# A change to a kernel

A Trainium2 kernel in Tile. Each change is traced through the code before it is run; then its result is given, and at the end why.

## The inputs

From the reference program:

~~~python
D_MODEL = 1024
BATCH = 1
SEQ = 128
DEPTH = 2
DEC_BATCH = 1
DEC_SEQ = 1024
PAST_LEN = 128
GRID_W = 64
N_MIXERS = 2
N_A = (DEPTH + 1) // 2
N_B = DEPTH // 2
HG_HEADS = 8
HG_DK = D_MODEL // HG_HEADS
HG_DV = D_MODEL // HG_HEADS
SCAN_CHUNK = 64
MIX_CHUNK = 128
ROWS_PER_CHUNK = MIX_CHUNK // GRID_W
CM_GROUPS = 8
CM_GROUP_W = D_MODEL // CM_GROUPS
D_FF = 4 * D_MODEL
N_MOD = 6
EPS = 1e-6
kernel_name = "hybrid_hgrn2_chunkmlp_diffusion_step"
_first_inputs = setup_inputs
_narrow_inputs = setup_inputs
~~~

The reference program's inputs, by name, type and shape:

~~~text
x_prompt: float32 [1, 128, 1024]
x_sample: float32 [1, 1024, 1024]
state_hgrn: float32 [1, 1, 2, 8, 128, 128]
c: float32 [1, 1024]
c_ctx: float32 [1024]
ada_w: float32 [2, 1024, 6144]
ada_b: float32 [2, 6144]
norm_mix_g: float32 [2, 1024]
norm_mlp_g: float32 [2, 1024]
mlp_w1: float32 [2, 1024, 4096]
mlp_w2: float32 [2, 4096, 1024]
hgrn_w_in: float32 [1, 1024, 5120]
hgrn_lb_logits: float32 [2, 2, 1024]
hgrn_onorm_g: float32 [1, 8, 128]
hgrn_w_out: float32 [1, 1024, 1024]
cm_w_in: float32 [1, 1024, 2048]
cm_ln_g: float32 [1, 1024]
cm_ln_b: float32 [1, 1024]
cm_w_s: float32 [1, 8, 128, 128]
cm_b_s: float32 [1, 8, 128]
cm_w_out: float32 [1, 1024, 1024]
final_norm_g: float32 [1024]
~~~

## The kernel

This version passes the check below. Parts that the changes do not touch are left out, as marked.

~~~python
from contextlib import ExitStack
import concourse.bass as bass
import concourse.tile as tile
from concourse import mybir
from concourse._compat import with_exitstack
F32 = mybir.dt.float32
F32R = mybir.dt.float32r
U8 = mybir.dt.uint8
AF = mybir.ActivationFunctionType
ALU = mybir.AluOpType
PSUM = bass.MemoryType.PSUM
EPS = 1e-6
T = 1152
NC = 9
TB = 384
NTB = 3
KD = 8
V_NORM_MIX = 0
V_NORM_MLP = 16
V_FINAL = 32
V_LN_G = 40
V_LN_B = 48
V_ONORM = 56
V_LOGIT = 64
V_COND = 96
V_ADA_B = 112
V_COLS = 208
def cut(t, off, dims):
    a = t[:]
    return bass.AP(a.tensor, a.offset + off, [list(a.ap[0])] + [list(d) for d in dims])
@with_exitstack
def kernel_body(
# ... lines 33 to 43 left out
    w1: bass.AP,
    w2: bass.AP,
    cw_u: bass.AP,
    cw_v: bass.AP,
# ... lines 48 to 53 left out
    yT: bass.AP,
    new_state: bass.AP,
):
    nc = tc.nc
    const = ctx.enter_context(tc.tile_pool(name="const", bufs=1))
    big = ctx.enter_context(tc.tile_pool(name="big", bufs=1))
    wpool = ctx.enter_context(tc.tile_pool(name="wpool", bufs=2))
    scr = ctx.enter_context(tc.tile_pool(name="scr", bufs=4))
    psum = ctx.enter_context(tc.tile_pool(name="psum", bufs=4, space=PSUM))
    vec_sb = const.tile([128, V_COLS], F32, name="vec_sb")
    nc.sync.dma_start(out=vec_sb, in_=vecs)
    id_sb = const.tile([128, 128], F32, name="id_sb")
    sel_sb = const.tile([128, 6], F32, name="sel_sb")
    pick = const.tile([128, 4], F32R, name="pick")
    mask_sb = const.tile([128, 5, 32], U8, name="mask_sb")
    ones_d = const.tile([128, 128], F32, name="ones_d")
    ones_h = const.tile([128, 128], F32, name="ones_h")
    eps_sb = const.tile([128, 1], F32, name="eps_sb")
    sc32 = const.tile([128, KD, 32], F32, name="sc32")
    sgc = const.tile([128, KD, 2], F32, name="sgc")
    mod = const.tile([128, 2, 48, 2], F32, name="mod")
    amod = const.tile([128, 4, KD, 2], F32, name="amod")
    lb = const.tile([128, 16], F32, name="lb")
    oml = const.tile([128, 16], F32, name="oml")
    lbm = const.tile([128, 16], F32, name="lbm")
    nc.vector.memset(ones_d, 1.0 / 1024.0)
    nc.vector.memset(ones_h, 1.0 / 128.0)
    nc.vector.memset(eps_sb, EPS)
    nc.vector.memset(sc32, 0.0)
    conds = vec_sb[:, V_COND:V_COND + 16].rearrange("p (k c) -> p k c", c=2)
    nc.scalar.activation(sgc, conds, AF.Sigmoid)
    nc.vector.tensor_tensor(out=sc32[:, :, 0:2], in0=conds, in1=sgc, op=ALU.mult)
    xtiles = {}
    def alloc_x():
        for k in range(KD):
            t = big.tile([128, T], F32, tag="X", name=f"x{k}", bufs=KD)
            xtiles[k] = t
    def ptile(name):
        return big.tile([128, TB], F32R, tag="P", name=name, bufs=48)
    def stile(name, n=TB):
        return scr.tile([128, n], F32, tag="s", name=name)
    def zps(name):
        return psum.tile([128, TB], F32, tag="z", name=name)
    def gps(name):
        return psum.tile([128, TB], F32, tag="g", name=name, bufs=3)
    def ranges(j):
        return [(0, 128, 0), (128, TB, 1)] if j == 0 else [(0, TB, 1)]
    def tbs(j):
        return slice(j * TB, (j + 1) * TB)
    specs = []
    for h in range(8):
        for sect in (3, 0, 1, 2, 4) if h == 0 else (4, 3, 0, 1, 2):
            specs.append((w_in[sect * 8 + h], [KD, 128], nc.gpsimd))
    for part in range(2):
        for p in range(4):
            specs.append((w_out[part, p], [2, 4, 128], nc.vector if part == 0 else nc.gpsimd))
    def mlp_specs(l):
        for b in range(8):
            for n in range(4):
                specs.append((w1[l, 4 * b + n], [KD, 128], nc.gpsimd if b == 0 else nc.vector))
            for p in range(4):
                specs.append((w2[l, b, p], [2, 4, 128], nc.gpsimd if b == 7 else nc.vector))
    mlp_specs(0)
    for half in range(2):
        for kp in range(4):
            specs.append((cw_v[half, kp], [2, 512], nc.gpsimd if half == 0 else nc.vector))
    for g in range(8):
        specs.append((cw_u[g], [KD, 128], nc.vector))
    for n in range(8):
        specs.append((cw_out[n], [KD, 128], nc.vector if n < 4 else nc.gpsimd))
    mlp_specs(1)
    wextra = []
# ... lines 126 to 129 left out
    def w_load():
        i = wstate["load"]
        if i >= len(specs):
            return
        src, shape, _ = specs[i]
        raw = wpool.tile([128] + shape, F32, tag="raw", name="wraw", bufs=2)
        nc.sync.dma_start(out=raw, in_=src)
        raws[i] = raw
        wstate["load"] += 1
    def w_split(dst=None):
        i = wstate["split"]
        if i >= len(specs):
            return
        if wstate["load"] <= i:
            w_load()
        _, shape, eng = specs[i]
        if dst:
            pool = None
        elif wextra:
            wrot[0] = (wrot[0] + 1) % 4
            pool, sfx = (wextra[0], "x") if wrot[0] < 2 else (wpool, "")
        else:
            pool, sfx = wpool, ""
        raw = raws.pop(i)
        if dst:
            hi, lo = dst
        else:
            hi = pool.tile([128] + shape, F32R, tag="wh" + sfx, name="whi")
            lo = pool.tile([128] + shape, F32R, tag="wl" + sfx, name="wlo")
        nc.scalar.activation(hi, raw, AF.Copy)
        eng.tensor_tensor(out=lo, in0=raw, in1=hi.bitcast(F32), op=ALU.subtract)
        whl[i] = (hi, lo)
        wstate["split"] += 1
        while wstate["load"] < min(len(specs), wstate["split"] + (2 if wextra else 1)):
            w_load()
    def w_next():
        i = wstate["use"]
        wstate["use"] += 1
        while wstate["split"] <= i:
            w_split()
        return whl.pop(i)
    def w_ahead(depth=None):
        d = depth if depth is not None else (3 if wextra else 1)
        n = 0
        while wstate["split"] < wstate["use"] + d and n < 2:
            w_split()
            n += 1
    def mm3(ps, wh, wl, act, n, k0=0, k1=None):
        for k in range(k0, n if k1 is None else k1):
            ah, al = act(k)
            nc.tensor.matmul(ps, wh(k), ah, start=(k == 0), stop=False)
            nc.tensor.matmul(ps, wh(k), al, start=False, stop=False)
            nc.tensor.matmul(ps, wl(k), ah, start=False, stop=(k == n - 1))
    def mm_k(ps, w, act):
        mm3(ps, lambda k: w[0][:, k, :], lambda k: w[1][:, k, :], act, KD)
    def mm_p(ps, w, n2, act):
        mm3(ps, lambda k: w[0][:, n2, k, :], lambda k: w[1][:, n2, k, :], act, 4)
    def split(dst_h, dst_l, src, eng):
        nc.scalar.activation(dst_h, src, AF.Copy)
        eng.tensor_tensor(out=dst_l, in0=src, in1=dst_h.bitcast(F32), op=ALU.subtract)
    def ada_vec(l, s0, per, load, bc_tile, part, junk_tile):
        n = 48 - s0
        todo = [(qt, g) for qt in range(4) for g in range(n // per)]
        ahead = [load(*t) for t in todo[:2 // per or 1]]
        bc = None
        for i, (qt, g) in enumerate(todo):
            if g == 0:
                bc = bc_tile()
                for hf in range(2):
                    row = stile("row", 256)
                    nc.sync.dma_start(out=row, in_=crow[qt, hf].to_broadcast([128, 256]))
                    b = bc[:, hf * 256:(hf + 1) * 256]
                    yield
                    nc.scalar.activation(b, row, AF.Sigmoid)
                    nc.vector.tensor_tensor(out=b, in0=b, in1=row, op=ALU.mult)
            raw = ahead.pop(0)
            for p in range(per):
                if p % 2 == 0:
                    yield
                s = s0 + per * g + p
                for c in range(2):
                    acc = mod[:, l, s, c:c + 1] if qt == 0 else part[:, s - s0, c:c + 1]
                    nc.vector.scalar_tensor_tensor(out=junk_tile(), in0=raw[:, p], scalar=1.0,
                                                   in1=bc[:, c * 256:(c + 1) * 256],
                                                   op0=ALU.mult, op1=ALU.mult, accum_out=acc)
            j = i + (2 // per or 1)
            if j < len(todo):
                ahead.append(load(*todo[j]))
            if g == n // per - 1:
                c0 = V_ADA_B + 48 * l + s0
                add = part if qt else vec_sb[:, c0:c0 + n].unsqueeze(2).to_broadcast([128, n, 2])
                nc.vector.tensor_tensor(out=mod[:, l, s0:], in0=mod[:, l, s0:], in1=add, op=ALU.add)
    def ada_vec0(junk_tile):
        def load(qt, g):
            raw = wpool.tile([128, 4, 256], F32, tag="raw", name="adav", bufs=2)
            nc.sync.dma_start(out=raw, in_=ada_w0[qt, g])
            return raw
        def bc_tile():
            return psum.tile([128, 512], F32, tag="n", name="bc", bufs=1)
        return ada_vec(0, 16, 4, load, bc_tile, mod[:, 1, 16:, :], junk_tile)
    def ada_vec1(pool):
        part = pool.tile([128, 48, 2], F32, name="part")
        def load(qt, s):
            raw = pool.tile([128, 1, 256], F32, tag="ada", name="adav", bufs=2)
            nc.sync.dma_start(out=raw, in_=ada_w1[qt, s])
            return raw
        def bc_tile():
            return pool.tile([128, 512], F32, tag="bc", name="bc", bufs=1)
        def junk_tile():
            return psum.tile([128, 256], F32, tag="g", name="junk", bufs=3)
        return ada_vec(1, 0, 1, load, bc_tile, part, junk_tile)
    def make_a(i, k0=0, k1=KD):
        l, sub = divmod(i, 2)
        sc = mod[:, l, 24 * sub + 8 + k0:24 * sub + 8 + k1, :]
        g0 = (V_NORM_MIX if sub == 0 else V_NORM_MLP) + 8 * l
        g = vec_sb[:, g0 + k0:g0 + k1].unsqueeze(2).to_broadcast([128, k1 - k0, 2])
        nc.vector.scalar_tensor_tensor(out=amod[:, i, k0:k1], in0=sc, scalar=1.0, in1=g, op0=ALU.add, op1=ALU.mult)
    accs = {}
    sq_pool = [scr, "s", 4]
    def sq_step(j, k, eng=None):
        xs = xtiles[k][:, tbs(j)]
        if j not in accs:
            acc = scr.tile([128, TB], F32, tag="acc", name="acc", bufs=1)
            nc.scalar.activation(acc, xs, AF.Square)
            accs[j] = acc
        else:
            p, tag, n = sq_pool
            sq = p.tile([128, TB], F32, tag=tag, name="sq", bufs=n)
            nc.scalar.activation(sq, xs, AF.Square)
            (eng or (nc.vector if k == 7 else nc.gpsimd)).tensor_tensor(out=accs[j], in0=accs[j], in1=sq, op=ALU.add)
    rstds = {}
    def rms_fin(j, pool=None):
        ss = psum.tile([128, TB], F32, tag="n", name="ss", bufs=1)
        nc.tensor.matmul(ss, ones_d, accs.pop(j), start=True, stop=True)
        r = (pool or scr).tile([128, TB], F32, tag="rstd", name="rstd", bufs=1)
        nc.scalar.activation(r, ss, AF.Sqrt, bias=eps_sb[:, 0:1])
        nc.vector.reciprocal(r, r)
        rstds[j] = r
    H = {}
    def norm_a(i, j, k):
        l, sub = divmod(i, 2)
        r = rstds[j]
        if k == KD - 1:
            rstds.pop(j)
        t = stile("nt")
        hh = ptile("hh")
        for a, b, c in ranges(j):
            sl = slice(j * TB + a, j * TB + b)
            av = amod[:, i, k, c:c + 1]
            bv = mod[:, l, 24 * sub + k, c:c + 1]
            nc.vector.scalar_tensor_tensor(out=t[:, a:b], in0=xtiles[k][:, sl], scalar=av, in1=r[:, a:b],
                                           op0=ALU.mult, op1=ALU.mult)
            nc.scalar.activation(hh[:, a:b], t[:, a:b], AF.Identity, bias=bv)
        return t, hh
    def norm_b(i, j, k, t, hh):
        l, sub = divmod(i, 2)
        hl = ptile("hl")
        for a, b, c in ranges(j):
            bv = mod[:, l, 24 * sub + k, c:c + 1]
            nc.vector.scalar_tensor_tensor(out=hl[:, a:b], in0=t[:, a:b], scalar=bv,
                                           in1=hh[:, a:b].bitcast(F32), op0=ALU.add, op1=ALU.subtract)
        H[k, j] = (hh, hl)
    def norm_gen(i, j, fin=True, k0=0, k1=KD):
        if fin:
            rms_fin(j)
            yield
        last = None
        for k in range(k0, k1):
            cur = norm_a(i, j, k)
            if last:
                norm_b(i, j, k - 1, *last)
                yield
            last = cur
        norm_b(i, j, k1 - 1, *last)
        yield
    def drain(g):
        for _ in g:
            pass
    def step(g):
        next(g, None)
    def hact(j):
        return lambda k: H[k, j]
    def resid(l, m, n, j, ps):
        for a, b, c in ranges(j):
            xs = xtiles[n][:, j * TB + a:j * TB + b]
            g = mod[:, l, 8 * m + n, c:c + 1]
            nc.vector.scalar_tensor_tensor(out=xs, in0=ps[:, a:b], scalar=g, in1=xs, op0=ALU.mult, op1=ALU.add)
    def qstep(queue):
        while queue:
            try:
                next(queue[0])
                return True
            except StopIteration:
                queue.pop(0)
        return False
    def qdrain(queue):
        while qstep(queue):
            pass
    def idle():
        return iter(())
    def first_groups(body, pend):
        ws = [w_next()]
        for j in range(NTB):
            for i in range(3):
                if j == 0 and i > 0:
                    ws.append(w_next())
                if i == 0 and j < 2:
                    while len(pend) > 2 - j:
                        qstep(pend)
                body(i, ws[i], j)
                if j == 2 and i > 0:
                    w_split()
                for _ in range(3):
                    qstep(pend)
                if j == 1 and i == 2:
                    qdrain(pend)
    def tail_groups(bodies, make_norm, per_step, lag, per_w):
        queue = []
        for j in range(NTB):
            for n, body in enumerate(bodies):
                if j and n == lag:
                    queue.append(make_norm(j - 1))
                body(j)
                for _ in range(per_step):
                    qstep(queue)
                if j == 0 and n < per_w:
                    w_ahead()
                if j == NTB - 1 and n >= per_w and n % per_w == 0:
                    w_split()
        queue.append(make_norm(NTB - 1))
        return queue
    with tc.manual_schedule():
        l0 = vec_sb[:, V_LOGIT:V_LOGIT + 16]
        l1 = vec_sb[:, V_LOGIT + 16:V_LOGIT + 32]
        nc.vector.tensor_tensor(out=lbm, in0=l0, in1=l1, op=ALU.max)
        nc.vector.tensor_tensor(out=lb, in0=l0, in1=lbm, op=ALU.subtract)
        nc.vector.tensor_tensor(out=oml, in0=l1, in1=lbm, op=ALU.subtract)
        nc.scalar.activation(lb, lb, AF.Exp)
        nc.scalar.activation(oml, oml, AF.Exp)
        nc.vector.tensor_tensor(out=oml, in0=oml, in1=lb, op=ALU.add)
        nc.vector.reciprocal(lbm, oml)
        nc.vector.tensor_tensor(out=lb, in0=lb, in1=lbm, op=ALU.mult)
        nc.vector.tensor_scalar(out=oml, in0=lb, scalar1=-1.0, scalar2=1.0, op0=ALU.mult, op1=ALU.add)
        alloc_x()
        nc.sync.dma_start(out=sel_sb, in_=sel)
        nc.vector.tensor_copy(pick, sel_sb[:, 2:6])
        for k in range(KD):
            nc.sync.dma_start(out=xtiles[k][:, tbs(0)], in_=xT[k, :, tbs(0)])
        zp0 = {}
        with tc.tile_pool(name="start", bufs=14, reuse_waits="tile") as sp:
            araw = {}
            def a_load(q):
                for kp in range(4):
                    raw = sp.tile([128, 2, 512], F32, tag="ada", name="adar")
                    nc.sync.dma_start(out=raw, in_=ada_w[q, kp])
                    araw[q, kp] = raw
            def a_mm(q):
                ps = psum.tile([128, 512], F32, tag="g", name="adaps", bufs=3)
                for kk in range(KD):
                    g = kk % 4
                    nc.tensor.matmul(ps[32 * g:32 * g + 32, :], sc32[:, kk, :], araw[q, kk // 2][:, kk % 2, :],
                                     start=(kk < 4), stop=(kk >= 4))
                sbs = []
                for hf in range(2):
                    sb = stile("adas", 256)
                    nc.scalar.activation(sb, ps[:, hf * 256:(hf + 1) * 256], AF.Copy)
                    sbs.append(sb)
                return sbs
            def a_mod(q, sbs):
                pt = psum.tile([128, 4, 2], F32, tag="g", name="adapt", bufs=3)
                for i in range(4):
                    nc.tensor.matmul(pt[:, i, :], sbs[i // 2][:, (i % 2) * 128:(i % 2 + 1) * 128], sel_sb[:, 0:2],
                                     start=True, stop=True)
                for hf in range(2):
                    s = 8 * (1 - hf) + 2 * q
                    c0 = V_ADA_B + s
                    nc.vector.tensor_tensor(out=mod[:, 0, s:s + 2, :], in0=pt[:, 2 * hf:2 * hf + 2, :],
                                            in1=vec_sb[:, c0:c0 + 2].unsqueeze(2).to_broadcast([128, 2, 2]), op=ALU.add)
                make_a(0, 2 * q, 2 * q + 2)
            def loads(j):
                for k in range(KD):
                    nc.sync.dma_start(out=xtiles[k][:, tbs(j)], in_=xT[k, :, tbs(j)])
            def squares(j, eng):
                for k in range(KD):
                    sq_step(j, k, eng)
            def norms(j, k0, k1):
                drain(norm_gen(0, j, False, k0, k1))
            w0s = {}
            def z0(sect, j, k0, k1):
                if (sect, j) not in zp0:
                    zp0[sect, j] = zps("zps")
                w = w0s[sect]
                mm3(zp0[sect, j], lambda k: w[0][:, k, :], lambda k: w[1][:, k, :], hact(j), KD, k0, k1)
            a_load(0)
            w_load()
            a_load(1)
            loads(1)
            w_load()
            a_load(2)
            squares(0, nc.vector)
            rms_fin(0, sp)
            sbs = a_mm(0)
            a_load(3)
            nc.sync.dma_start(out=id_sb, in_=ident)
            loads(2)
            a_mod(0, sbs)
            w0s[3] = w_next()
            norms(0, 0, 2)
            z0(3, 0, 0, 2)
            a_mod(1, a_mm(1))
            norms(0, 2, 4)
            z0(3, 0, 2, 4)
            squares(1, nc.vector)
            w0s[0] = w_next()
            rms_fin(1)
            z0(0, 0, 0, 4)
            a_mod(2, a_mm(2))
            norms(0, 4, 6)
            z0(3, 0, 4, 6)
            z0(0, 0, 4, 6)
            norms(1, 0, 4)
            z0(3, 1, 0, 4)
            sbs = a_mm(3)
            z0(0, 1, 0, 4)
            a_mod(3, sbs)
            norms(0, 6, 8)
            z0(3, 0, 6, 8)
            z0(0, 0, 6, 8)
        for k, _ in enumerate(norm_gen(0, 1, False, 4, 8)):
            sq_step(2, 2 * k, nc.vector)
            sq_step(2, 2 * k + 1, nc.vector)
        def start_norms():
            for _ in norm_gen(0, 2):
                yield
            mk = stile("mk", 160)
            nc.sync.dma_start(out=mk, in_=masks)
            nc.vector.tensor_copy(mask_sb.rearrange("p l t -> p (l t)"), mk)
            yield
        pend0 = start_norms()
        OG = {}
        ogt = {}
        with tc.tile_pool(name="gla", bufs=1, reuse_waits="tile") as gla:
            def z_groups(h):
                st = {}
                def silu(dst):
                    def f(j, ps):
                        s = stile("sig")
                        nc.scalar.activation(s, ps, AF.Sigmoid)
                        nc.vector.tensor_tensor(out=dst[:, tbs(j)], in0=ps, in1=s, op=ALU.mult)
                    return f
                def vtok(vt):
                    def f(j, ps):
                        s = stile("vT")
                        nc.scalar.activation(s, ps, AF.Copy)
                        return lambda: vtr(vt, j, s)
                    return f
                def vtr(vt, j, s):
                    tp = gps("vtp")
                    for c in range(3):
                        nc.tensor.transpose(tp[:, c * 128:(c + 1) * 128], s[:, c * 128:(c + 1) * 128], id_sb)
                    nc.scalar.activation(vt[:, 3 * j:3 * j + 3, :], tp.rearrange("p (c v) -> p c v", v=128), AF.Copy)
                def gate(F, d):
                    def f(j, ps):
                        Fs = F[:, d, tbs(j)]
                        nc.scalar.activation(Fs, ps, AF.Sigmoid)
                        nc.gpsimd.tensor_scalar(out=Fs, in0=Fs, scalar1=oml[:, 8 * d + h:8 * d + h + 1],
                                                scalar2=lb[:, 8 * d + h:8 * d + h + 1], op0=ALU.mult, op1=ALU.add)
                    return f
                evs = {}
                def begin(sect):
                    if h == 0 and sect in w0s:
                        w = w0s[sect]
                    elif h == 0 and sect == 1:
                        t = gla.tile([128, 2, T], F32R, tag="K", name="w2")
                        w_split([t[:, i, 0:1024].rearrange("p (k n) -> p k n", n=128) for i in range(2)])
                        w = w_next()
                    else:
                        w = w_next()
                    if sect == 4:
                        og = big.tile([128, T], F32, tag="X", name=f"og{h}", bufs=KD)
                        ogt[h] = og
                        st["og"] = og
                        ev = silu(og)
                    elif sect == 3:
                        st["v"] = gla.tile([128, NC, 128], F32, tag="vtok", name="vtok", bufs=2)
                        ev = vtok(st["v"])
                    elif sect == 0:
                        st["q"] = gla.tile([128, T], F32, tag="q", name="q")
                        ev = silu(st["q"])
                    else:
                        if sect == 1:
                            st["F"] = gla.tile([128, 2, T], F32, tag="F", name="F")
                        ev = gate(st["F"], sect - 1)
                    evs[sect] = (w, ev)
                seq = [(sect, j) for sect in (4, 3, 0, 1, 2) for j in range(NTB)]
                if h == 0:
                    seq = [(3, 0), (0, 0), (3, 1), (0, 1), (1, 0), (1, 1), (3, 2), (0, 2), (1, 2)]
                    seq += [(sect, j) for sect in (2, 4) for j in range(NTB)]
                post = None
                for sect, j in seq:
                    if sect not in evs:
                        begin(sect)
                    w, ev = evs[sect]
                    if h == 0 and (sect, j) in zp0:
                        ps = zp0[sect, j]
                        if j == 1:
                            z0(sect, 1, 4, 8)
                    else:
                        ps = zps("zps")
                        mm_k(ps, w, hact(j))
                    if post:
                        post()
                    post = ev(j, ps)
                    if (sect in (2, 4) or sect == 0 and j == 2) if h == 0 else j == 0:
                        w_ahead()
                    yield st
                if post:
                    post()
            order = [(0, 0), (1, 2), (0, 1), (1, 1), (0, 2), (1, 0)]
            def gla_gen(h, st):
                q, F, vt, og = st["q"], st["F"], st["v"], st["og"]
                K = gla.tile([128, 2, T], F32, tag="K", name="K")
                Q = gla.tile([128, 2, T], F32, tag="Q", name="Q")
                A = gla.tile([128, NC, 128], F32, tag="A", name="A")
                A32 = gla.tile([128, NC, 32], F32, tag="A32", name="A32")
                spare[:] = [cut(A, 0, [[1, 256]]), cut(A32, 0, [[1, 256]])]
                TT = gla.tile([128, T + T // 2], F32, tag="TT", name="TT")
                for j in range(NTB):
                    nc.gpsimd.tensor_scalar(out=K[:, :, tbs(j)], in0=F[:, :, tbs(j)], scalar1=-1.0, scalar2=1.0,
                                            op0=ALU.mult, op1=ALU.add)
                ks = gla.tile([128, T], F32, tag="km", name="ks", bufs=2)
# ... lines 561 to 563 left out
                def kmix(hh):
                    return cut(K, 0, [[2 * hh, T // (2 * hh)], [T + hh, 2], [1, hh]])
                def kview(km, hh):
                    return km.rearrange("p (b two i) -> p b two i", two=2, i=hh)
                def blocks(name, lhs, cs, m, rhs):
                    ps = psum.tile([128, len(cs), m], F32, tag="g", name=name, bufs=3)
                    for i, c in enumerate(cs):
                        for b in range(128 // m):
                            t0 = c * 128 + m * b
                            nc.tensor.matmul(ps[m * b:m * b + m, i, :], lhs[:, t0:t0 + m], rhs(c, b),
                                             start=True, stop=True)
                    return ps
                def spread(ps, cs, m):
                    for b in range(128 // m):
                        nc.scalar.activation(A[m * b:m * b + m, cs, m * (b ^ 1):m * (b ^ 1) + m],
                                             ps[m * b:m * b + m], AF.Copy)
                km = gla.tile([128, T], F32, tag="km", name="km", bufs=2)
                nc.scalar.activation(kview(km, 1), kmix(1), AF.Copy)
                yield
                yield
                ps = blocks("aps", ks, range(NC), 32, lambda c, b: q[:, c * 128 + 32 * b:c * 128 + 32 * b + 32])
                nc.scalar.activation(A32, ps, AF.Copy)
                yield
                Tcur, t0c = F, 0
                hh = 1
                for lev in range(7):
# ... lines 590 to 595 left out
                    else:
                        pss = [blocks("lps", km, cs, hh, lambda c, b: Q[:, 1 - b % 2, c * 128 + hh * (b ^ 1):
                                                                        c * 128 + hh * (b ^ 1) + hh])
                               for cs in ([range(NC)] if lev == 5 else [range(5), range(5, NC)])]
                    nc.gpsimd.tensor_tensor(out=cut(Tn, t0n, [[1, n]]), in0=cut(Tcur, t0c, [[2, n]]),
                                            in1=cut(Tcur, t0c + 1, [[2, n]]), op=ALU.mult)
                    nc.vector.tensor_tensor(out=kmix(hh), in0=kview(km, hh),
                                            in1=cut(Tcur, t0c + 1, [[2, nb], [n - 1, 2], [0, hh]]), op=ALU.mult)
                    if lev < 6:
                        km = gla.tile([128, T], F32, tag="km", name="km", bufs=2)
                        nc.scalar.activation(kview(km, 2 * hh), kmix(2 * hh), AF.Copy)
                    q0 = cut(Q, 0, [[2 * hh, nb], [1, hh]])
                    q1 = cut(Q, T + hh, [[2 * hh, nb], [1, hh]])
                    nc.vector.tensor_tensor(out=q0, in0=q0, in1=cut(Tcur, t0c + n + 1, [[2, nb], [0, hh]]), op=ALU.mult)
                    nc.vector.tensor_tensor(out=q1, in0=q1, in1=cut(Tcur, t0c, [[2, nb], [0, hh]]), op=ALU.mult)
                    if lev < 5:
                        nc.vector.copy_predicated(A32, mask_sb[:, lev:lev + 1, :].to_broadcast([128, NC, 32]), pss[0])
                    elif lev == 5:
                        spread(pss[0], slice(0, NC), 32)
                        for b in range(4):
                            nc.scalar.activation(A[32 * b:32 * b + 32, :, 32 * b:32 * b + 32],
                                                 A32[32 * b:32 * b + 32], AF.Copy)
                    else:
                        spread(pss[0], slice(0, 5), 64)
                        spread(pss[1], slice(5, NC), 64)
                    Tcur, t0c = Tn, t0n
                    hh *= 2
                    yield
                S = []
                for d in range(2):
                    Sd = gla.tile([128, 8, 128], F32, tag="km", name=f"S{d}", bufs=2)
                    S.append(Sd)
                    nc.sync.dma_start(out=Sd[:, 0 if d == 0 else 7, :], in_=state[d, h])
                for part in range(2):
                    for d, j in order[3 * part:3 * part + 3]:
                        tp = gps("ktp")
                        for c in range(3):
                            t0 = (3 * j + c) * 128
                            nc.tensor.transpose(tp[:, c * 128:(c + 1) * 128], K[:, d, t0:t0 + 128], id_sb)
                        nc.scalar.activation(K[:, d, tbs(j)], tp, AF.Copy)
                    yield
                for part in range(2):
                    for d, j in order[3 * part:3 * part + 3]:
# ... lines 639 to 641 left out
                        for c in cs:
                            nc.tensor.matmul(ups[:, (c % 3) * 128:(c % 3 + 1) * 128], K[:, d, c * 128:(c + 1) * 128],
                                             vt[:, c, :], start=True, stop=True)
                        for c in cs:
# ... lines 646 to 677 left out
                ss = psum.tile([128, n4], F32, tag="g", name="oss", bufs=3)
# ... lines 679 to 684 left out
                rh = scr.tile([128, n4], F32R, tag="s", name="rh")
                rl = scr.tile([128, n4], F32R, tag="s", name="rl")
# ... lines 687 to 689 left out
                for b in range(4):
                    rp = psum.tile([128, n4], F32, tag="g", name="orp", bufs=3)
# ... lines 692 to 698 left out
            def split_og(h, j):
                oh = ptile("oh")
                ol = ptile("ol")
                split(oh, ol, ogt[h][:, tbs(j)], nc.vector if h % 2 else nc.gpsimd)
                OG[h, j] = (oh, ol)
            def out_group(part, w, np_, n2, j):
                ps = zps("wops")
                mm_p(ps, w, n2, lambda k: OG[4 * part + k, j])
                resid(0, 2, 2 * np_ + n2, j, ps)
# ... lines 708 to 756 left out
        rest = ctx.enter_context(tc.tile_pool(name="rest", bufs=2, reuse_waits="tile"))
# ... lines 758 to 764 left out
        def wo_body(np_, n2):
            def f(j):
                if np_ not in ws:
                    ws[np_] = w_next()
                out_group(1, ws[np_], np_, n2, j)
                sq_step(j, 2 * np_ + n2)
            return f
        pend = tail_groups([wo_body(p, n2) for p in range(4) for n2 in range(2)], lambda j: norm_gen(1, j), 1, 3, 2)
        def mlp(l, pend, make_norm, yp, ada):
            hid = {}
            def a_body(n, w, j):
                ps = zps("aps1")
                mm_k(ps, w, hact(j))
                rl = stile("rl")
                nc.scalar.activation(rl, ps, AF.Relu)
                sq = stile("sqh")
                nc.scalar.activation(sq, rl, AF.Square)
                hh = yp.tile([128, TB], F32R, tag="Y", name="hidh")
                hl = yp.tile([128, TB], F32R, tag="Y", name="hidl")
                split(hh, hl, sq, nc.vector)
                hid[n % 4, j] = (hh, hl)
            def b_body(w, np_, n2, j):
                ps = zps("bps")
                mm_p(ps, w, n2, lambda k: hid[k, j])
                resid(l, 5, 2 * np_ + n2, j, ps)
# ... lines 790 to 814 left out
                    def t_body(np_, n2):
                        def f(j):
                            if np_ not in ws:
                                ws[np_] = w_next()
                            b_body(ws[np_], np_, n2, j)
                            sq_step(j, 2 * np_ + n2)
                        return f
# ... lines 822 to 826 left out
        with tc.tile_pool(name="y0", bufs=24, reuse_waits="tile") as yp:
            with tc.tile_pool(name="adap", bufs=1, reuse_waits="tile") as ap:
                pend = mlp(0, pend, lambda j: norm_gen(2, j), yp, ada_vec1(ap))
        def gmlp(gm, pend):
            v = gm.tile([128, NC, 1024], F32, name="v")
            while len(pend) > 2:
                qstep(pend)
            s_load(gm, 0)
            for half in range(2):
                ws = [w_next()]
                for c in range(NC):
                    j, o = divmod(c, 3)
                    ps = psum.tile([128, 512], F32, tag="z", name="vps")
                    for k in range(KD):
                        if len(ws) <= k // 2:
                            ws.append(w_next())
                        wh, wl = ws[k // 2]
                        ah = H[k, j][0][:, o * 128:(o + 1) * 128]
                        al = H[k, j][1][:, o * 128:(o + 1) * 128]
                        nc.tensor.matmul(ps, ah, wh[:, k % 2, :], start=(k == 0), stop=False)
                        nc.tensor.matmul(ps, ah, wl[:, k % 2, :], start=False, stop=False)
                        nc.tensor.matmul(ps, al, wh[:, k % 2, :], start=False, stop=(k == KD - 1))
                        if c == NC - 1 and k % 2 == 1 and k < KD - 1:
                            w_split()
                    nc.scalar.activation(v[:, c, half * 512:(half + 1) * 512], ps, AF.Gelu_apprx_tanh)
                    if half == 0 and c < 6:
                        for _ in range(4):
                            qstep(pend)
                        if c == 2:
                            while len(pend) > 1:
                                qstep(pend)
                        if c == 5:
                            qdrain(pend)
                    if half == 1 and o == 2:
                        ln(gm, v, j)
            return v
        def ln(gm, v, j):
            mv = gm.tile([128, 3, 2], F32, tag="mv", name="mv", bufs=1)
            for i in range(3):
                bs = gm.tile([128, 2, 6], F32, tag="bs", name="bs", bufs=1)
# ... lines 867 to 869 left out
            rs = gm.tile([128, 3], F32, tag="lnr", name="lnr", bufs=1)
            nc.scalar.activation(rs, mv[:, :, 1], AF.Sqrt, bias=eps_sb[:, 0:1])
            nc.vector.reciprocal(rs, rs)
            for i in range(3):
                vc = v[:, 3 * j + i, :]
# ... lines 875 to 877 left out
        def s_load(gm, g):
            wsg = gm.tile([128, 128], F32, tag="wsg", name="wsg", bufs=2)
            nc.sync.dma_start(out=wsg, in_=w_s[g])
            bsg = gm.tile([128, 128], F32, tag="bsg", name="bsg", bufs=2)
            nc.sync.dma_start(out=bsg, in_=b_s[g:g + 1, :].to_broadcast([128, 128]))
            sw[g] = (wsg, bsg)
        def gmlp2(gm, v):
            US = {}
            c3 = "p (c t) -> p c t"
            def spatial(g, j, u, wsg, bias):
                sp = gps("sps")
                for c in range(3):
                    nc.tensor.matmul(sp[:, c * 128:(c + 1) * 128], v[:, 3 * j + c, g * 128:(g + 1) * 128], wsg,
                                     start=True, stop=True)
                s = stile("s")
                nc.vector.scalar_tensor_tensor(out=s.rearrange(c3, t=128), in0=sp.rearrange(c3, t=128),
                                               scalar=vec_sb[:, V_LN_G + g:V_LN_G + g + 1],
                                               in1=bias.unsqueeze(1).to_broadcast([128, 3, 128]),
                                               op0=ALU.mult, op1=ALU.add)
                us = v[:, 3 * j:3 * j + 3, g * 128:(g + 1) * 128]
                nc.vector.tensor_tensor(out=us, in0=s.rearrange(c3, t=128), in1=u.rearrange(c3, t=128), op=ALU.mult)
            def us_split(g, j):
                uh = ptile("uh")
                ul = ptile("ul")
                src = v[:, 3 * j:3 * j + 3, g * 128:(g + 1) * 128]
                nc.scalar.activation(uh.rearrange(c3, t=128), src, AF.Copy)
                eng = nc.gpsimd if g % 4 == 3 else nc.vector
                eng.tensor_tensor(out=ul.rearrange(c3, t=128), in0=src, in1=uh.bitcast(F32).rearrange(c3, t=128),
                                  op=ALU.subtract)
                US[g, j] = (uh, ul)
            for g in range(8):
                w = w_next()
                wsg, bias = sw.pop(g)
                bsg = bias
                if g + 1 < 8:
                    s_load(gm, g + 1)
                for j in range(NTB):
# ... lines 915 to 918 left out
                    if j == 0:
                        w_ahead()
                        rps = psum.tile([128, 128], F32, tag="g", name="rowsum", bufs=3)
                        nc.tensor.matmul(rps, ones_h, wsg, start=True, stop=True)
                        nc.vector.scalar_tensor_tensor(out=bias, in0=rps, scalar=lnb[:, g:g + 1],
                                                       in1=bsg, op0=ALU.mult, op1=ALU.add)
                    spatial(g, j, u, wsg, bias)
                    if g == 7:
                        for gg in range(8):
                            us_split(gg, j)
            def o_body(n, w, j):
                ps = zps("cops")
                mm_k(ps, w, lambda k: US[k, j])
                resid(1, 2, n, j, ps)
            for n in range(4):
                w = w_next()
                for j in range(NTB):
                    o_body(n, w, j)
                    if j == 0:
                        w_ahead()
                    if j == 1:
                        sq_step(0, n)
            ws = {}
            def t_body(i):
                def f(j):
                    if i not in ws:
                        ws[i] = w_next()
                    o_body(4 + i, ws[i], j)
                    if j > 0:
                        sq_step(j, i)
                    sq_step(j, 4 + i)
                return f
            return tail_groups([t_body(i) for i in range(4)], lambda j: norm_gen(3, j), 2, 1, 1)
        lnb = const.tile([128, KD], F32, name="lnb")
        nc.vector.tensor_scalar(out=lnb, in0=vec_sb[:, V_LN_B:V_LN_B + 8], scalar1=128.0, scalar2=None, op0=ALU.mult)
        with tc.tile_pool(name="gm", bufs=1, reuse_waits="tile") as gm:
            v = gmlp(gm, pend)
            pend = gmlp2(gm, v)
        def final_gen(j):
            rms_fin(j)
            yield
            r = rstds.pop(j)
            for k in range(KD):
                y = stile("y")
                nc.vector.scalar_tensor_tensor(out=y, in0=xtiles[k][:, tbs(j)],
                                               scalar=vec_sb[:, V_FINAL + k:V_FINAL + k + 1], in1=r,
                                               op0=ALU.mult, op1=ALU.mult)
                nc.sync.dma_start(out=yT[k, :, tbs(j)], in_=y)
                yield
        with tc.tile_pool(name="y1", bufs=24, reuse_waits="tile") as yp:
            qdrain(mlp(1, pend, final_gen, yp, idle()))
def _layout(i):
    import numpy as np
    def f(a):
        return np.ascontiguousarray(a)
    def cols(a):
        return a.reshape(-1, 128).T
    out = {}
    x = np.concatenate([i["x_prompt"][0], i["x_sample"][0]], axis=0)
    out["xT"] = f(x.T.reshape(KD, 128, T))
    cond = np.stack([cols(i["c_ctx"]), cols(i["c"][0])], axis=2).reshape(128, 16)
    out["vecs"] = f(np.concatenate([
# ... lines 981 to 991 left out
    out["w1"] = f(i["mlp_w1"].reshape(2, 8, 128, 32, 128).transpose(0, 3, 2, 1, 4))
    out["w2"] = f(i["mlp_w2"].reshape(2, 8, 4, 128, 4, 2, 128).transpose(0, 1, 4, 3, 5, 2, 6))
    cw = i["cm_w_in"][0]
    out["cw_u"] = f(cw[:, :1024].reshape(8, 128, 8, 128).transpose(2, 1, 0, 3))
# ... lines 996 to 1004 left out
    out["sel"] = sel
    s = np.arange(128)[:, None, None] % 32
    t = np.arange(32)[None, None, :]
    h = (1 << np.arange(5))[None, :, None]
    out["masks"] = f(((s // (2 * h) == t // (2 * h)) & (s // h != t // h)).astype(np.float32).reshape(128, 160))
    return out
_OUTS = [("yT", (KD, 128, T)), ("new_state", (2, 8, 128, 128))]
def kernel(**inputs):
    import numpy as np
    import concourse.bacc as bacc
    from concourse.bass_utils import run_bass_kernel_spmd
    nc = bacc.Bacc("TRN2", target_bir_lowering=False, num_devices=1)
    arrays = _layout({k: np.asarray(v) for k, v in inputs.items()})
    args = [nc.dram_tensor(n, a.shape, mybir.dt.from_np(a.dtype), kind="ExternalInput").ap() for n, a in arrays.items()]
    for n, shape in _OUTS:
        args.append(nc.dram_tensor(n, shape, F32, kind="ExternalOutput").ap())
# ... lines 1021 to 1026 left out
~~~

## The check

Each version is built for the chip and then run in the instruction-level simulator with its race detector on. The run must end, and the outputs must be finite and agree with the reference within bounds. A version can fail by a data race, a semaphore race, a deadlock, NaN or inf, wrong values, a read of memory that it has not written, or a refusal by the build. The simulator fills memory that was never written with NaN and refuses most reads of bytes that still belong to an earlier tile. Tile gives a tile its slot at its first write; tiles of one tag take their slots in the order in which the code first writes them, while other ready work may be reordered; a deadlock over slots is found when the kernel is built.

## Change 1, to the kernel above

~~~diff
--- before.py
+++ after.py
@@ -66,7 +66,7 @@
     sel_sb = const.tile([128, 6], F32, name="sel_sb")
     pick = const.tile([128, 4], F32R, name="pick")
     mask_sb = const.tile([128, 5, 32], U8, name="mask_sb")
-    ones_d = const.tile([128, 128], F32, name="ones_d")
+    ones_d = const.tile([128, 32], F32, name="ones_d")
     ones_h = const.tile([128, 128], F32, name="ones_h")
     eps_sb = const.tile([128, 1], F32, name="eps_sb")
     sc32 = const.tile([128, KD, 32], F32, name="sc32")
@@ -258,12 +258,25 @@
             nc.scalar.activation(sq, xs, AF.Square)
             (eng or (nc.vector if k == 7 else nc.gpsimd)).tensor_tensor(out=accs[j], in0=accs[j], in1=sq, op=ALU.add)
     rstds = {}
-    def rms_fin(j, pool=None):
-        ss = psum.tile([128, TB], F32, tag="n", name="ss", bufs=1)
-        nc.tensor.matmul(ss, ones_d, accs.pop(j), start=True, stop=True)
+    rq = {}
+    n4 = TB // 4
+    def rms_a(j):
+        ss = psum.tile([128, n4], F32, tag="n", name="ss", bufs=1)
+        acc = accs.pop(j)
+        for b in range(4):
+            nc.tensor.matmul(ss[32 * b:32 * b + 32], ones_d, acc[:, b * n4:(b + 1) * n4], start=True, stop=True)
+        q = scr.tile([128, n4], F32, tag="rq", name="rq", bufs=1)
+        nc.scalar.activation(q, ss, AF.Sqrt, bias=eps_sb[:, 0:1])
+        nc.vector.reciprocal(q, q)
+        rq[j] = q
+    def rms_b(j, pool=None):
+        rp = psum.tile([128, TB], F32, tag="n", name="rp", bufs=1)
+        q = rq.pop(j)
+        for b in range(4):
+            nc.tensor.matmul(rp[:, b * n4:(b + 1) * n4], sel_sb[:, 2 + b:3 + b].to_broadcast([128, 128]), q,
+                             start=True, stop=True)
         r = (pool or scr).tile([128, TB], F32, tag="rstd", name="rstd", bufs=1)
-        nc.scalar.activation(r, ss, AF.Sqrt, bias=eps_sb[:, 0:1])
-        nc.vector.reciprocal(r, r)
+        nc.scalar.activation(r, rp, AF.Copy)
         rstds[j] = r
     H = {}
     def norm_a(i, j, k):
@@ -291,7 +304,10 @@
         H[k, j] = (hh, hl)
     def norm_gen(i, j, fin=True, k0=0, k1=KD):
         if fin:
-            rms_fin(j)
+            if j not in rq:
+                rms_a(j)
+                yield
+            rms_b(j)
             yield
         last = None
         for k in range(k0, k1):
@@ -348,6 +364,7 @@
         for j in range(NTB):
             for n, body in enumerate(bodies):
                 if j and n == lag:
+                    rms_a(j - 1)
                     queue.append(make_norm(j - 1))
                 body(j)
                 for _ in range(per_step):
@@ -412,8 +429,10 @@
             def squares(j, eng):
                 for k in range(KD):
                     sq_step(j, k, eng)
-            def norms(j, k0, k1):
-                drain(norm_gen(0, j, False, k0, k1))
+            def norms(j, k0, k1, sq=()):
+                for _, k in zip(norm_gen(0, j, False, k0, k1), list(sq) + [None] * KD):
+                    if k is not None:
+                        sq_step(2, k, nc.gpsimd)
             w0s = {}
             def z0(sect, j, k0, k1):
                 if (sect, j) not in zp0:
@@ -427,7 +446,8 @@
             w_load()
             a_load(2)
             squares(0, nc.vector)
-            rms_fin(0, sp)
+            rms_a(0)
+            rms_b(0, sp)
             sbs = a_mm(0)
             a_load(3)
             nc.sync.dma_start(out=id_sb, in_=ident)
@@ -439,26 +459,37 @@
             a_mod(1, a_mm(1))
             norms(0, 2, 4)
             z0(3, 0, 2, 4)
+            w0s[0] = w_next()
             squares(1, nc.vector)
-            w0s[0] = w_next()
-            rms_fin(1)
             z0(0, 0, 0, 4)
-            a_mod(2, a_mm(2))
+            rms_a(1)
+            sbs = a_mm(2)
+            rms_b(1)
+            a_mod(2, sbs)
+            norms(1, 0, 2)
+            z0(3, 1, 0, 2)
+            z0(0, 1, 0, 2)
             norms(0, 4, 6)
             z0(3, 0, 4, 6)
             z0(0, 0, 4, 6)
-            norms(1, 0, 4)
-            z0(3, 1, 0, 4)
             sbs = a_mm(3)
-            z0(0, 1, 0, 4)
+            norms(1, 2, 4)
+            z0(3, 1, 2, 4)
+            z0(0, 1, 2, 4)
             a_mod(3, sbs)
-            norms(0, 6, 8)
+            norms(0, 6, 8, (0, 1))
             z0(3, 0, 6, 8)
             z0(0, 0, 6, 8)
-        for k, _ in enumerate(norm_gen(0, 1, False, 4, 8)):
-            sq_step(2, 2 * k, nc.vector)
-            sq_step(2, 2 * k + 1, nc.vector)
+            norms(1, 4, 6, (2, 3))
+            z0(3, 1, 4, 6)
+            z0(0, 1, 4, 6)
+            norms(1, 6, 8, (4, 5))
+            z0(3, 1, 6, 8)
+            z0(0, 1, 6, 8)
+            sq_step(2, 6, nc.gpsimd)
+            sq_step(2, 7, nc.gpsimd)
         def start_norms():
+            yield
             for _ in norm_gen(0, 2):
                 yield
             mk = stile("mk", 160)
@@ -469,6 +500,9 @@
         OG = {}
         ogt = {}
         with tc.tile_pool(name="gla", bufs=1, reuse_waits="tile") as gla:
+            t = gla.tile([128, 2, T], F32R, tag="K", name="w2")
+            w_split([t[:, i, 0:1024].rearrange("p (k n) -> p k n", n=128) for i in range(2)])
+            w0s[1] = w_next()
             def z_groups(h):
                 st = {}
                 def silu(dst):
@@ -499,10 +533,6 @@
                 def begin(sect):
                     if h == 0 and sect in w0s:
                         w = w0s[sect]
-                    elif h == 0 and sect == 1:
-                        t = gla.tile([128, 2, T], F32R, tag="K", name="w2")
-                        w_split([t[:, i, 0:1024].rearrange("p (k n) -> p k n", n=128) for i in range(2)])
-                        w = w_next()
                     else:
                         w = w_next()
                     if sect == 4:
@@ -532,8 +562,6 @@
                     w, ev = evs[sect]
                     if h == 0 and (sect, j) in zp0:
                         ps = zp0[sect, j]
-                        if j == 1:
-                            z0(sect, 1, 4, 8)
                     else:
                         ps = zps("zps")
                         mm_k(ps, w, hact(j))
@@ -955,7 +983,10 @@
             v = gmlp(gm, pend)
             pend = gmlp2(gm, v)
         def final_gen(j):
-            rms_fin(j)
+            if j not in rq:
+                rms_a(j)
+                yield
+            rms_b(j)
             yield
             r = rstds.pop(j)
             for k in range(KD):
~~~

### Trace

1. Hunks in order.
   - `ones_d` shrinks to [128, 32].
   - `rms_fin` becomes `rms_a` (`ss` [128, 96], PSUM tag "n"; `q`, scr tag "rq", bufs=1) and `rms_b` (`rp` [128, 384], tag "n"; `r`, tag "rstd").
   - `norm_gen` and `final_gen` call `rms_a` only if `j not in rq`, with one more yield.
   - `tail_groups` calls `rms_a(j - 1)` when the norm is queued.
   - `norms` takes `sq` and squares block 2.
   - The start sequence is reordered, and the `z0` parts 4..8 of j=1 move into it.
   - `start_norms` gains a yield.
   - The `w2` tile and its split move ahead of `z_groups`.
   - `final_gen` is changed in the same way as `norm_gen`.

2. Shapes of `rms_a`. For b=0..3, `ones_d` is K=128, M=32, and the moving operand is `acc[:, 96b:96b+96]`. The output is `ss[32b:32b+32]`, 32 by 96, starting at partition 0, 32, 64 or 96. Does each `start=True` spoil a neighbour? The Trainium skill's PSUM page bounds the zero region to the bank times the quadrants written, and each matmul writes its own quadrant; nothing accumulates either. All 128 rows of `ss` are written before `nc.scalar.activation(q, ss, ...)`. Quadrant b holds the mean square of tokens 96b..96b+95, since `ones_d` is still 1/1024.

3. Shapes of `rms_b`. The stationary operand is `sel_sb[:, 2 + b:3 + b].to_broadcast([128, 128])`, F32, and `q` is F32 [128, 96]. The output is 128 by 96 at columns 96b, and 384 columns make 1536 bytes, one bank. The second `start=True` clears bits and not data, so earlier columns survive. `sel_sb` is loaded by `nc.sync.dma_start(out=sel_sb, in_=sel)` before the first `rms_b`.
   Do columns 2..5 select quadrant b with total weight one? The lines of `_layout` that fill `sel` are left out, and so is the matmul into "orp". The printed `pick` copy of columns 2:6, with `ss` [128, n4] and four "orp" tiles, shows the same pattern in use, but the values themselves cannot be read.

4. Space. "rq" adds 96*4 = 384 bytes and `ones_d` gives back 96*4 = 384. PSUM stays at z 4 + g 3 + n 1 = 8 banks.

5. Slots of "n" and "rq" at bufs=1. If `rms_a(1)` were written before `rms_b(0)`, `q` of 1 would wait for `q` of 0, whose reader would need the "n" bank held by `ss` of 1: a cycle. Does the tail do this?
   - Wo tail (8 bodies, per_step 1, lag 3): at j=1, n=3, `rms_a(0)` runs; the `qstep` after that body runs `rms_b(0)`. By j=2, n=2 there have been 5+3 = 8 steps. At j=2, n=3 `rms_a(1)` finds `rq[0]` consumed. The ninth step ends norm 0, and n=4 runs `rms_b(1)`.
   - `gmlp2` tail (4 bodies, 2 steps, lag 1): `rms_a(0)` comes at j=1, n=1, followed by `rms_b(0)`. Eight steps pass by j=2, n=0, then `rms_a(1)`.
   - Block 2 runs `rms_a(2)` inside its own generator, after norm 1 has ended.

   The order a, b, a, b holds in both, so the cycle never forms.

6. "acc" has bufs=1. At j=1, n=0 the Square into the new acc waits for the `ss` matmuls that read acc 0, which are written at n=3. In between, PE runs `out_group` for n=0..2 on resident weights, and DVE frees the z banks through `resid`. Neither needs the blocked Square. `rms_a` now comes ahead of body 3 rather than after it, which shortens that wait. The reciprocal on DVE waits for Squares whose `xs` come from residuals already written, so there is no loop.

7. Start, block 1. `squares(1)`, then `rms_a(1)`, `a_mm(2)`, `rms_b(1)`, `a_mod(2)`. Tag "s" (4 slots) holds two `adas` tiles here, and `rms_b` takes none. After `sbs = a_mm(3)`, `norms(1, 2, 4)` adds two `nt` tiles: 2+2 = 4. Their readers are written before any further "s" tile. `a_mod(3, sbs)` then frees the two older ones before `norms(0, 6, 8)`. It fits exactly.

8. Modulation before use. `norms(1,0,2)` follows `a_mod(0)`; `norms(1,2,4)` follows `a_mod(1)`; `norms(0,4,6)` and `norms(1,4,6)` follow `a_mod(2)`; both 6..8 ranges follow `a_mod(3)`. `rstds[0]` and `rstds[1]` are popped only at k=7, the last k of each.

9. The zip. `norm_gen` over two k yields twice. The padded list has at least 8 items, so zip asks the generator a third time and exhausts it, and both `norm_b` calls run. Squares of block 2 are k = 0,1 then 2,3 then 4,5 then 6,7. Acc 2 is first written after `rms_a(1)` was written, so its slot comes free. All eight are summed before `rms_a(2)`.

10. `z0` coverage. (3,0) and (0,0) get k 0..8. (3,1) and (0,1) get 0..2, 2..4, 4..6, 6..8, with start at k=0 and stop at k=7. Four z tiles fill four banks, each group in its own bank. The removed `z0(sect, 1, 4, 8)` is fully replaced.

11. Weights. Specs 0, 1, 2 are sections 3, 0, 1, and they go to `w0s[3]`, `w0s[0]`, `w0s[1]` in that order. `begin(1)` now meets `sect in w0s`. The `w2` tile overlies the closed "start" pool, whose readers (`a_mm`, the norms of block 0) are all written earlier. At (0,2) `w_ahead` splits spec 3 into the slot of spec 0, whose last use at (3,2) is already written.

12. `start_norms` now needs 1+2+8 = 11 steps for `H[7, 2]` and a twelfth for the mask, against 9 and 10 before. Six yields of `z_groups(0)` precede (3,2). The loop that steps `pend0` is in lines left out, so its rate is unseen; two steps per yield would give 12, enough. The old count of 9 already needed more than one per yield, or a drain.

13. Weighing. No fault is found in the printed lines. The riskiest new access is the single "rq"/"n" slot pair across `rms_a(j - 1)` and the queued `rms_b`; it is closed by `qstep(queue)` right after the body where the norm is appended. The remaining doubts are the unseen `pend0` driver and the `sel` values. The forecast is that the version passes.

Verdict before the run: it passes the check (chance of passing: 83 in 100).

### Result

The version passed the check.

## Why change 1 passed

A near version deadlocked:

~~~text
DeadlockException: Deadlock detected!
Tile wraw_9417 (needed by I-9418, InstDMACopy from kernel.py::136) is waiting for a slot of tag 'raw' of pool 'wpool' (bufs=2); all of that tag's slots are held by wraw_8974, wraw_9025.
Tile acc_9350 (needed by I-9351, InstActivation from kernel.py::253) is waiting for a slot of tag 'acc' (without tag= or offset=, a tile's tag is its name) of pool 'scr' (bufs=1); all of that tag's slots are held by acc_9167.
Tile wops_9471 (needed by I-9472, InstMatmult from kernel.py::180) is waiting for a slot of tag 'z' of pool 'psum' (bufs=4); all of that tag's slots are held by wops_9361, wops_9387, wops_9419, wops_9445.
[cut]
~~~

From that version to this one:

~~~diff
--- before.py
+++ after.py
@@ -305,6 +305,7 @@
     def norm_gen(i, j, fin=True, k0=0, k1=KD):
         if fin:
-            rms_a(j)
-            yield
+            if j not in rq:
+                rms_a(j)
+                yield
             rms_b(j)
             yield
@@ -364,4 +365,5 @@
             for n, body in enumerate(bodies):
                 if j and n == lag:
+                    rms_a(j - 1)
                     queue.append(make_norm(j - 1))
                 body(j)
@@ -982,6 +984,7 @@
             pend = gmlp2(gm, v)
         def final_gen(j):
-            rms_a(j)
-            yield
+            if j not in rq:
+                rms_a(j)
+                yield
             rms_b(j)
             yield
~~~

The tight place is the single "acc" slot in `tail_groups`, at j=2 of the output-projection tail (8 bodies, one step each, lag 3). Body 0 writes a Square into the new acc, which waits for the readers of acc 1 in `rms_a(1)`.

In the near version `rms_a(j)` and its `yield` made `norm_gen` ten steps. Five ran at j=1 and five after bodies 0 to 4 of j=2, so `rms_a(1)` came only after body 5. ACT stood at the Square (`acc_9350`, slot held by `acc_9167`). In the step after body 0, `norm_a` writes `hh` of k=4 on ACT, behind the Square, and `norm_b` then writes `hl` of k=3 on DVE. Both tiles have tag "P", whose tiles are first written in code order, so DVE stopped at that `hl`, before the `resid` of body 1. The z slots of bodies 1 to 4 (`wops_9361` to `wops_9445`) stayed held, and body 5 (`wops_9471`) blocked PE ahead of the `ss` matmuls. The raw load waited behind stalled splits. The body numbers are inferred from `wraw_9417`, loaded between bodies 2 and 3.

Now `rms_a(j - 1)` is written before `body(j)` at n=3, so only bodies 1 and 2 separate the Square from its release, against four z slots. `if j not in rq` stops a second call. The old nine-step norm put `rms_fin(1)` after body 4: exactly four slots. The rule comes from the message and the code's slot counts.

On a chip. No chip run of this version is shown, and a pass in the simulator leaves that open.

The trace in hindsight. The forecast was right, but its main reason was a different risk. Step 13 calls the "rq"/"n" pair the riskiest access; the near version's message names acc, z and raw. Step 6 came closest, yet tested only j=1, where no norm is queued. At j=2 norm 0's DVE work does need ACT, which is stuck at the Square, so its closure does not reach the dangerous trip.

Step 6 is false in "PE runs `out_group` for n=0..2": body 0's matmuls precede the Square, so bodies 1 and 2 lie between. Step 5's counts hold: eight steps by n=2, the ninth after body 3, `rms_b(1)` after body 4. Step 13 is therefore false for j=2 of this tail in saying that the pair is closed by `qstep(queue)` right after the body where the norm is appended: that step is norm 0's last, and `rms_b(1)` comes one body later.

Steps 3 and 12 rested on the left-out `sel` values and `pend0` loop; the pass settles both for the checker.

To carry over. When a change adds a step to a queued generator that releases a one-slot tile, recount, for every trip including the last, how many PSUM tiles are written between the blocked write and its release, and whether their readers' engine depends on the blocked one.
